# A change to a kernel

A Trainium2 kernel in Tile. Each change is traced through the code before it is run; then its result is given, and at the end why.

## The inputs

From the reference program:

~~~python
D_MODEL = 1024
BATCH = 1
SEQ = 256
DEPTH = 2
HEAD_DIM = 64
ATTN_SCALE = HEAD_DIM ** -0.5
SWA_HEADS = D_MODEL // 128
SWA_KV_HEADS = SWA_HEADS // 4
SWA_GROUP = SWA_HEADS // SWA_KV_HEADS
SWA_WINDOW = 128
SWA_BLOCK = 128
SC_WIDTH = D_MODEL // 2
SC_KSIZE = 3
MOBA_HEADS = D_MODEL // 128
MOBA_BLOCK = 256
MOBA_TOPK = 3
MOBA_QCHUNK = 32
N_ALIBI_HEADS = SWA_HEADS + MOBA_HEADS
FFN_HIDDEN = -(-8 * D_MODEL // (3 * 256)) * 256
ALPHA = (2 * DEPTH) ** 0.25
BETA = (8 * DEPTH) ** -0.25
LN_EPS = 1e-5
A_Q = SWA_HEADS * HEAD_DIM
A_KV = SWA_KV_HEADS * HEAD_DIM
C_QKV = MOBA_HEADS * HEAD_DIM
PROJ_SIZES = (A_Q, A_KV, A_KV,
              SC_WIDTH, SC_WIDTH, SC_WIDTH,
              C_QKV, C_QKV, C_QKV,
              D_MODEL, D_MODEL, D_MODEL)
PROJ_SPLITS = tuple(int(s) for s in np.cumsum(PROJ_SIZES)[:-1])
PROJ_WIDTH = int(sum(PROJ_SIZES))
CTX_LEN = 256
GRID_W = 64
EPS = 1e-6
HALF = 0.5
D_FF = 2816
N_ADA = 9
CONV_CH = 384
CONV_K = 31
N_HEADS = 8
def setup_inputs(seed=0):
    out = dict(first_inputs(seed))
    for name, value in second_inputs(seed + 1).items():
        if name != "x":
            out[name + "_2"] = value
    return out
def setup_inputs(seed=0):
    import zlib
    import numpy as np
    out = dict(_drawn_inputs(seed))
    spreads = {}
    factors = {'attn_sinks': 8.0,
     'ctx_2': 4.66,
     'g_ffn1_2': 8.0,
     'g_mix_2': 8.0,
     'b_dw_2': 32.433,
     'ln_g_conv_2': 46.503,
     'ln_b_conv_2': 51.507,
     'b_pw_conv_2': 32.049,
     'g_qnorm_2': 8.0,
     'w_uq_2': 2.749,
     'g_kvnorm_2': 8.0,
     'b_fourier_2': 31.445,
     'b_bgate_2': 24.105,
     'g_ffn2_2': 8.0,
     'g_final_2': 7.764}
    for name, (base, spread) in spreads.items():
        noise = np.random.default_rng([zlib.crc32(name.encode()), seed]).standard_normal(out[name].shape)
        drawn = base * np.exp(spread * noise) if base else spread * noise
        out[name] = jnp.asarray(drawn.astype(out[name].dtype))
    for name, factor in factors.items():
        out[name] = (out[name] * factor).astype(out[name].dtype)
    return out
~~~

## The kernel

This version passes the check below. Parts that the changes do not touch are left out, as marked.

~~~python
import contextlib
import math
import numpy as np
import concourse.bass as bass
import concourse.tile as tile
from concourse import mybir
from concourse.masks import make_identity
F32 = mybir.dt.float32
F32R = mybir.dt.float32r
BF16 = mybir.dt.bfloat16
I32 = mybir.dt.int32
AF = mybir.ActivationFunctionType
ALU = mybir.AluOpType
AX = mybir.AxisListType
PSUM = bass.MemoryType.PSUM
P = 128
D = 1024
KD = D // P
T = 256
DEPTH = 2
NHID = 22
ALPHA = (2 * DEPTH) ** 0.25
NADA = 72
ADA = [2.6, 9, 2.4, 1.35, 1.2, 15, 8]
CONV_RATE = [1, 4, 3, 3]
APART = 4
ATTN_START = [2, 2]
BIG = 1.0e30
GROUPS = [(0, 4), (4, 10), (10, 16), (16, 22)]
EARLY = [(0, 2), (2, 4), (4, 6), (6, 12)]
GROUPS_E = [(0, 4), (4, 8), (8, 12), (12, 17), (17, 22)]
PERM_HEADS = [0, 4, 1, 5, 2, 6, 3, 7]
A_Q, A_K, A_V, B_H, B_B, B_C, C_Q, C_K, C_V, G_A, G_B, G_C = 0, 4, 5, 6, 10, 14, 18, 22, 26, 30, 38, 46
W1_G1 = [A_K, A_V, A_Q, A_Q + 1, A_Q + 2, A_Q + 3, C_Q, C_Q + 1]
W1_G2 = [C_K, C_K + 1, C_Q + 2, C_K + 2, C_Q + 3, C_K + 3]
Z_A, Z_G, Z_CQ, Z_CKV, Z_KR, Z_F = 0, 3, 6, 9, 11, 12
W2_G1 = [Z_CKV, Z_CKV + 1, Z_KR, Z_CQ, Z_CQ + 1, Z_CQ + 2, Z_G, Z_A]
W2_G2 = [Z_G + 1, Z_A + 1, Z_G + 2, Z_A + 2]
BRANCHES = (2, 0, 1)
def _tiles(w):
    k, m = w.shape
    return w.reshape(k // P, P, m // P, P).transpose(0, 2, 1, 3)
def _chunks(blocks):
    a = np.concatenate(blocks, axis=0)
    n = a.shape[0]
    return a.reshape(n // 8, 8, P, P).transpose(0, 2, 1, 3).reshape(n // 8, P, 8 * P)
def _km(t, ms, ks=None):
    ks = range(t.shape[0]) if ks is None else ks
    return np.stack([t[k, m] for k in ks for m in ms])
def _mk(t, ms, ks=None):
    ks = range(t.shape[0]) if ks is None else ks
    return np.stack([t[k, m] for m in ms for k in ks])
def _wo(t):
    return np.concatenate([_km(t, range(4)), _mk(t, range(4, KD))])
# ... lines 55 to 57 left out
    def gu(hs):
        return np.stack([t[k, h] for h in hs for t in (tg, tu) for k in range(KD)])
    def down(hs):
        return _mk(td, range(KD), hs)
    g = [list(range(a, b)) for a, b in groups]
    for i in range(0, 4, outer):
        out.append(np.stack([t[k, h] for k in range(KD) for h in g[0][i:i + outer] for t in (tg, tu)]))
# ... lines 65 to 69 left out
def _head_cols(w, perm):
    k, m = w.shape
    return w.reshape(k, m // 64, 64)[:, perm].reshape(k, m)
def _rope_perm():
    return np.array([8, 9, 10, 11, 12, 13, 14, 15, 0, 1, 2, 3, 4, 5, 6, 7,
                     24, 25, 26, 27, 28, 29, 30, 31, 16, 17, 18, 19, 20, 21, 22, 23])
# ... lines 76 to 90 left out
        b.append(np.stack([x[k, m] for m in range(KD) for x in br for k in range(4)]))
# ... lines 92 to 122 left out
def _cols(v):
    return v.reshape(-1, P).T
# ... lines 125 to 128 left out
    parts, at, n = [], {}, 0
    def add(name, a):
        nonlocal n
        parts.append(a)
        at[name] = (n, a.shape[1])
        n += a.shape[1]
# ... lines 135 to 165 left out
    half = np.concatenate([np.cos(a2)[:, :P + 1], -np.sin(a2)[:, 1:P]], axis=1) * norm
    dft = np.concatenate([np.cos(a1), np.sin(a1), half[:P], half[P:]], axis=1)
    return dist, rope, dft.astype(np.float32)
class Weights:
    def __init__(self, kb, dram, ahead_split, ahead_load):
        self.kb, self.dram, self.n = kb, dram, dram.shape[0]
        self.loaded = self.split = self.pos = 0
        self.raw, self.parts = {}, {}
        self.ahead_split, self.ahead_load = ahead_split, ahead_load
        self.hold = None
        self.guard, self.guarded = None, range(0)
    def load(self, upto):
        kb = self.kb
        while self.loaded < min(upto, self.n):
            c = self.loaded
            m = 1 if c < 2 else min(kb.CPD, self.n - c)
            raw = kb.sb.tile([P, kb.CPD, 1024], F32, tag="raw", bufs=kb.NRAW, name=f"raw{c}")
            self.last_load = kb.nc.sync.dma_start(raw[:, :m, :], self.dram[c:c + m].rearrange("c p f -> p c f"))
            for j in range(m):
                self.raw[c + j] = raw[:, j, :]
            self.loaded += m
    def do_split(self, upto):
        kb = self.kb
        while self.split < min(upto, self.n):
# ... lines 190 to 192 left out
            hi = kb.sb.tile([P, 8, P], F32R, tag="wh", bufs=kb.NSPLIT, name=f"wh{c}")
            lo = kb.sb.tile([P, 8, P], F32R, tag="wl", bufs=kb.NSPLIT, name=f"wl{c}")
# ... lines 195 to 204 left out
    def catch_up(self):
        if self.split < self.pos + self.ahead_split:
            with self.kb.tc.issue_after(self.kb.last_root.ins):
                self.do_split(self.split + 1)
    def get(self):
        c = self.pos
        self.pos += 1
        self.load(c + 1 + self.ahead_load)
        self.do_split(c + 1 + self.ahead_split - (c == self.hold))
        return self.parts.pop(c)
class Kernel:
    NRAW, NSPLIT, NS, NADA, CPD = 6, 6, 45, 2, 1
    def __init__(self, tc, sb, ps, aps, vec_at):
        self.tc, self.nc, self.sb, self.ps = tc, tc.nc, sb, ps
        self.aps, self.vec_at = aps, vec_at
        self.n = 0
        self.sides = []
        self.last_root = None
        self.ticks = 0
        self.ada_jobs, self.ada_next = [], 0.0
        self.cur, self.cur_i = None, 8
    def act(self, out, in_, func, bias=0.0, scale=1.0, accum_out=None):
        kw = {}
        if not (isinstance(bias, float) and bias == 0.0):
            kw["bias"] = bias
        if not (isinstance(scale, float) and scale == 1.0):
            kw["scale"] = scale
        if accum_out is not None:
            kw["accum_out"] = accum_out
        return self.nc.scalar.activation(out, in_, func, **kw)
    def tt(self, out, a, b, op):
        self.nc.vector.tensor_tensor(out, a, b, op)
    def stt(self, out, a, s, b, op0, op1):
        return self.nc.vector.scalar_tensor_tensor(out, a, s, b, op0, op1)
    def ts(self, out, a, s1, s2, op0, op1=None):
        if op1 is None:
            self.nc.vector.tensor_scalar(out, a, s1, None, op0)
        else:
            self.nc.vector.tensor_scalar(out, a, s1, s2, op0, op1)
    def slot(self, name, r=False, shape=(P, 2, T)):
        self.n += 1
        return self.sb.tile(list(shape), F32R if r else F32, tag="s", bufs=self.NS, name=f"{name}_{self.n}")
    def nn(self):
        self.n += 1
        return self.n
    def small(self, name, n=2):
        self.n += 1
        return self.sb.tile([P, n], F32, tag="small", bufs=24, name=f"{name}_{self.n}")
    def bank(self, tag, name):
        self.n += 1
        return self.ps.tile([P, 2, T], F32, tag=tag, bufs={"mm": 4, "at": 2}.get(tag, 1), name=f"{name}_{self.n}")
    def vec(self, name, l=0):
        a, n = self.vec_at[(name, l)]
        return self.vecs[:, a:a + n]
    def after_root(self):
        return self.tc.issue_after(self.last_root.ins) if self.last_root else contextlib.nullcontext()
    def tick(self):
        self.ticks += 1
        if self.ada_jobs and self.ticks >= self.ada_next:
            self.ada_next += self.ada_jobs[0][1]
            self.ada_jobs.pop(0)[2]()
        with self.tc.issue_after(self.last_mm.ins):
            for s in list(self.sides):
                if next(s, "end") == "end":
                    self.sides.remove(s)
    def finish(self, side):
        if side in self.sides:
            self.sides.remove(side)
        for _ in side:
            pass
    def wtile(self):
        if self.cur_i == 8:
            if self.cur is not None:
                self.tick()
            self.cur, self.cur_i = self.w.get(), 0
        i = self.cur_i
        self.cur_i += 1
        return self.cur[0][:, i, :], self.cur[1][:, i, :]
    def wchunk(self):
        if self.cur is not None:
            self.tick()
        self.cur, self.cur_i = self.w.get(), 8
        return self.cur
    def mm(self, out, a, b, start, stop):
        return self.nc.tensor.matmul(out, a, b, start=start, stop=stop)
    def mm3(self, out, a, b, start, stop):
        self.mm(out, a[0], b[0], start, False)
        self.mm(out, a[0], b[1], False, False)
        self.last_mm = self.mm(out, a[1], b[0], False, stop)
    def split_pair(self, name, src, scale=1.0):
        hi = self.slot(name + "h", True)
        lo = self.slot(name + "l", True)
        self.split_into(hi, lo, src, scale)
        return hi, lo
    def split_into(self, hi, lo, src, scale=1.0):
        self.act(hi, src, AF.Copy, scale=scale)
        if scale == 1.0:
            self.tt(lo, src, hi.bitcast(F32), ALU.subtract)
        else:
            self.stt(lo, src, scale, hi.bitcast(F32), ALU.mult, ALU.subtract)
    def split_affine(self, hi, lo, src, bias):
        a = self.act(hi, src, AF.Identity, bias=bias)
        return a, self.stt(lo, src, bias, hi.bitcast(F32), ALU.add, ALU.subtract)
    def linear(self, nm, xs, ks, done, first_outer=0, name="mm"):
        i = 0
        if first_outer:
            banks = [self.bank("mm", name) for _ in range(first_outer // 2)]
            for kk, k in enumerate(ks):
                for m in range(first_outer):
                    w = self.wtile()
                    lastk = kk == len(ks) - 1
                    self.mm3(banks[m // 2][:, m % 2, :], w, xs[k], kk == 0 and m % 2 == 0, lastk and m % 2 == 1)
            for b in range(first_outer // 2):
                done(b, banks[b], 2)
            i = first_outer
        while i < nm:
            n = min(2, nm - i)
            bank = self.bank("mm", name)
            for j in range(n):
                for kk, k in enumerate(ks):
                    w = self.wtile()
                    self.mm3(bank[:, j, :], w, xs[k], kk == 0, kk == len(ks) - 1)
            done(i // 2, bank, n)
            i += n
    def linear_tiles(self, xs, ks, done, name="mm", outer=False, hold=False):
        if hold:
            self.w.hold = self.w.pos + -(-(KD * len(ks) - (8 - self.cur_i)) // 8) - 1
        if outer:
            banks = [self.bank("mm", name) for _ in range(2)]
            for kk, k in enumerate(ks):
                for m in range(4):
                    self.mm3(banks[m // 2][:, m % 2, :], self.wtile(), xs[k],
                             kk == 0 and m % 2 == 0, kk == len(ks) - 1 and m % 2 == 1)
            for m in range(4):
                done(m, banks[m // 2][:, m % 2, :])
        for m in range(4 if outer else 0, KD):
            if m % 2 == 0 or m >= KD - 2:
                bank = self.bank("mm", name)
            for kk, k in enumerate(ks):
                self.mm3(bank[:, m % 2, :], self.wtile(), xs[k], kk == 0, kk == len(ks) - 1)
            if m >= KD - 2:
                done(m, bank[:, m % 2, :])
            elif m % 2:
                for j in range(2):
                    done(m - 1 + j, bank[:, j, :])
    def rsqrt(self, nv, n=2, keep=False):
# ... lines 351 to 354 left out
        if keep:
            y = self.sb.tile([P, n], F32, tag="root", bufs=2, name=f"root_{self.nn()}")
        else:
            y = self.small("rs", n)
        def square():
            for j in range(n):
                self.stt(t[:, j:j + 1], nv[:, j:j + 1], y[:, j:j + 1], y[:, j:j + 1], ALU.mult, ALU.mult)
        self.ts(y.bitcast(I32), nv.bitcast(I32), -0.5, float(np.float32(magic)), ALU.mult, ALU.add)
        square()
        self.stt(w, t, 10 / 3 * s0 * s0, t, ALU.add, ALU.mult)
# ... lines 365 to 368 left out
    def colsum(self, parts, tag="st"):
        n = len(parts)
        bank = self.bank(tag, "cs")
        for b in range(2):
            for j, t in enumerate(parts):
                self.nc.tensor.transpose(bank[:, b, j * P:(j + 1) * P], t[:, b * P:(b + 1) * P], self.ident)
        out = self.small("cs")
        self.nc.vector.tensor_reduce(out, bank[:, :, :n * P], AX.X, ALU.add)
        return out
    def spread(self, out, v):
        for b in range(2):
            self.nc.tensor.transpose(out[:, b * P:(b + 1) * P], v[:, b:b + 1].to_broadcast([P, P]), self.ident)
    def setup(self):
        nc, sb = self.nc, self.sb
# ... lines 383 to 389 left out
        self.vecs = sb.tile([P, nv], F32, name="vecs")
        self.ident = sb.tile([P, P], F32, name="ident")
        self.ones768 = sb.tile([P, P], F32, name="ones768")
# ... lines 393 to 395 left out
        self.dist = sb.tile([P, 2, 384], F32, name="dist")
        nc.sync.dma_start(self.dist, a["dist"].rearrange("p (a b) -> p a b", a=2))
        self.rope = sb.tile([P, T], F32, name="rope")
        self.dft_h = sb.tile([P, 768], F32R, name="dft_h")
        self.dft_l = sb.tile([P, 768], F32R, name="dft_l")
        self.cb = sb.tile([P, 2, D], F32, name="cb")
        nc.sync.dma_start(self.cb[:, 0, :], a["c"].partition_broadcast(P))
        nc.sync.dma_start(self.cb[:, 1, :], a["c_ctx"].partition_broadcast(P))
        self.mods = sb.tile([P, DEPTH, 2, NADA], F32, name="mods")
        self.convpad = sb.tile([P, 3, T + 32], F32, name="convpad")
        nc.gpsimd.memset(self.convpad, 0.0)
        self.cpad = [sb.tile([P, T + 2], F32, name=f"cpad{j}") for j in range(2)]
        for j in range(2):
            nc.gpsimd.memset(self.cpad[j], 0.0)
    def setup_late(self):
        nc = self.nc
        nc.scalar.dma_start(self.rope, self.aps["rope"])
        d = [self.slot("dft") for _ in range(2)]
        for j in range(2):
            n = min(512, 768 - 512 * j)
            f = d[j].rearrange("p a b -> p (a b)")[:, :n]
            nc.scalar.dma_start(f, self.aps["dft"][:, 512 * j:512 * j + n])
            self.split_into(self.dft_h[:, 512 * j:512 * j + n], self.dft_l[:, 512 * j:512 * j + n], f)
    def ada_plan(self, l, lo, hi, every, wait=None):
        def job(c):
            def run():
                raw = self.sb.tile([P, 1024], F32, tag="ada", bufs=self.NADA, name=f"ada{l}_{c}")
                with self.tc.issue_after(self.w.last_load.ins):
                    self.nc.sync.dma_start(raw, self.aps["w_ada"][l, c])
                for s in range(2):
                    if s == 1 and l == DEPTH - 1 and c >= 40:
                        continue
                    junk = self.sb.tile([P, 1024], BF16, tag="junk", bufs=1, name=f"junk{l}_{c}_{s}")
                    with self.tc.issue_after(self.w.last_split.ins), self.after_root():
                        self.nc.vector.scalar_tensor_tensor(
                            junk, raw, 1.0, self.cb[:, s, :], ALU.mult, ALU.mult,
                            accum_out=self.mods[:, l, s, c:c + 1])
# ... lines 433 to 436 left out
            def silu():
                with self.tc.issue_after(self.w.last_hi.ins):
                    self.act(self.cb, self.cb, AF.Silu)
            self.ada_jobs.append(((0, 0), every, silu))
        self.ada_jobs += [((l, c), every, job(c)) for c in range(lo, hi)]
    def ada_flush(self, key):
        while self.ada_jobs and self.ada_jobs[0][0] < key:
            self.ada_jobs.pop(0)[2]()
    def ada_add(self, l, s, n0, n1):
        m = self.mods[:, l, s, n0:n1]
        self.tt(m, m, self.vec("b_ada_2", l)[:, n0:n1], ALU.add)
        return m
    def ada_ready(self, l, i):
        n0, n1 = 3 * i * KD, (3 * i + 2) * KD
        self.ada_flush((l, n1))
        for s in range(2):
            if l == DEPTH - 1 and s == 1 and n1 > 40:
                continue
            m = self.ada_add(l, s, n0, n1)
            self.mod[(s, "sh", i)] = m[:, :KD]
            am = self.sb.tile([P, KD], F32, tag=f"am{s}{i}", name=f"am{l}_{s}{i}")
            g = self.vec(("g_ffn1_2", "g_mix_2", "g_ffn2_2")[i], l)
            self.stt(am, m[:, KD:], 1.0, g, ALU.add, ALU.mult)
            self.amul[(s, i)] = am
    def ada_gate(self, l, i):
        n0, n1 = (3 * i + 2) * KD, (3 * i + 3) * KD
        self.ada_flush((l, n1))
        for s in range(2):
            if l == DEPTH - 1 and s == 1 and n1 > 40:
                continue
            gt = self.ada_add(l, s, n0, n1)
            if i != 1:
                hg = self.sb.tile([P, KD], F32, tag=f"hg{s}{i}", name=f"hg{l}_{s}{i}")
                self.ts(hg, gt, 0.5, None, ALU.mult)
                gt = hg
            self.hgt[(s, i)] = gt
    def layer_vectors(self, l):
        hb = self.sb.tile([P, 24], F32, tag="hbg", name=f"hbg{l}")
        self.ts(hb, self.vec("b_bgate_2", l), 0.5, None, ALU.mult)
        self.hbg = hb
        wd = self.sb.tile([P, 93], F32, tag="wdw", name=f"wdw{l}")
        self.ts(wd, self.vec("w_dw_2", l), 0.5, None, ALU.mult)
        self.wdw = wd
        lb = self.sb.tile([P, 3], F32, tag="hlb", name=f"hlb{l}")
        self.ts(lb, self.vec("ln_b_conv_2", l), 0.5, None, ALU.mult)
        self.hlb = lb
    def ffn_act(self, name, bank, tmp, j):
        t = tmp[:, j, :]
        self.act(t, bank[:, 0, :], AF.Silu)
        self.tt(t, t, bank[:, 1, :], ALU.mult)
    def ffn_single(self, name, xs, outer, add, before_last=lambda: None):
        mid = {}
        def gu(hs, first_outer=0):
            state = {}
            def done(i, bank, n):
                if i % 2 == 0:
                    state["t"] = self.slot(name + "m")
                self.ffn_act(name, bank, state["t"], i % 2)
                if i % 2 == 1:
                    hi, lo = self.split_pair(name + "mid", state["t"])
                    for j in range(2):
                        mid[hs[i - 1 + j]] = (hi[:, j, :], lo[:, j, :])
            self.linear(2 * len(hs), xs, range(KD), done, first_outer, name)
        def half(psum, k):
            w, x = self.wtile(), xs[k]
            wide = lambda: self.mm(psum.rearrange("p a b -> p (a b)"), w[0], x[2], k == 0, k == KD - 1)
            if k == 0:
                wide()
            self.last_mm = self.mm(psum[:, 0, :], w[1], x[0], False, False)
            if k:
                self.last_mm = wide()
        def gu_wide(hs):
            for i in range(len(hs)):
                if i % 2 == 0:
                    t, u = self.slot(name + "m"), self.slot(name + "u")
                for o in (t, u):
                    bank = self.bank("mm", name)
                    for k in range(KD):
                        half(bank, k)
                    self.act(o[:, i % 2, :], bank[:, 1, :], AF.Copy)
                    self.tt(o[:, i % 2, :], bank[:, 0, :], o[:, i % 2, :], ALU.add)
                self.act(t[:, i % 2, :], t[:, i % 2, :], AF.Silu)
                if i % 2:
                    self.tt(t, t, u, ALU.mult)
                    hi, lo = self.split_pair(name + "mid", t)
                    for j in range(2):
                        mid[hs[i - 1 + j]] = (hi[:, j, :], lo[:, j, :])
        def down(hs, last):
            self.linear_tiles(mid, hs, lambda m, psum: add(m, psum, last), name + "d")
        g = [list(range(a, b)) for a, b in GROUPS]
        if outer == 4:
            gu(g[0], 8)
        else:
            gu(g[0][:2], 4)
            gu(g[0][2:], 4)
        more = gu_wide if len(xs[0]) == 3 else gu
        more(g[1])
        down(g[0], False)
        more(g[2])
        down(g[1], False)
        more(g[3])
        before_last()
        down(g[2], False)
        down(g[3], True)
    def ffn_both(self, name, us, add, ctx_done=lambda: None):
        mid = {}
        def act(hs, i, bg, bu):
            t = self.slot(name + "m")
            self.act(t, bg, AF.Silu)
            self.tt(t, t, bu, ALU.mult)
            mid[hs[i]] = self.split_pair(name + "mid", t)
        def prod(out, w, x, start, stop):
            f = out.rearrange("p a b -> p (a b)")
            self.mm3(f, w, tuple(p.rearrange("p a b -> p (a b)") for p in x), start, stop)
        def gu_outer(hs):
            ws = []
            ts = [self.slot(name + "m") for _ in hs]
            for s in (1, 0):
                banks = [self.bank("mm", name) for _ in hs]
                n = 0
                for k in range(KD):
                    x = tuple(p[:, s, :] for p in us[k])
                    for m in range(2 * len(hs)):
                        if s == 1:
                            ws.append(self.wtile())
                        self.mm3(banks[m // 2][:, m % 2, :], ws[n], x,
                                 k == 0 and m % 2 == 0, k == KD - 1 and m % 2 == 1)
                        n += 1
                for i in range(len(hs)):
                    self.ffn_act(name, banks[i], ts[i], s)
            for i in range(len(hs)):
                mid[hs[i]] = self.split_pair(name + "mid", ts[i])
        def gu_outer_shared(hs):
            banks = [self.bank("mm", name) for _ in range(2 * len(hs))]
            for k in range(KD):
                for m in range(2 * len(hs)):
                    prod(banks[m], self.wtile(), us[k], k == 0, k == KD - 1)
            for i in range(len(hs)):
                act(hs, i, banks[2 * i], banks[2 * i + 1])
        def gu(hs):
            for i in range(len(hs)):
                b = [self.bank("mm", name) for _ in range(2)]
                for m in range(2):
                    for k in range(KD):
                        prod(b[m], self.wtile(), us[k], k == 0, k == KD - 1)
                act(hs, i, *b)
        def down(hs, last):
            apart = APART if last else KD
            for m in range(apart):
                b = self.bank("mm", name + "d")
                for j, k in enumerate(hs):
                    prod(b, self.wtile(), mid[k], j == 0, j == len(hs) - 1)
                for s in (1, 0):
                    add(s, m, b[:, s, :], last)
# ... lines 591 to 613 left out
    def early_chunks(self, n):
        a, b = EARLY[n]
        return 2 * (b - a)
    def early_tiles(self, n):
        a, b = EARLY[n]
        return [(self.sb.tile([P, 2, T], F32, tag="em", bufs=3, name=f"em_{self.nn()}"),
                 self.slot("emh", True), self.slot("eml", True)) for _ in range(a, b, 2)]
    def ffn_early(self, n, tiles):
        hs = list(range(*EARLY[n]))
        if not hs:
            return
        def done(i, bank, _):
            t, hi, lo = tiles[i // 2]
            self.ffn_act("e", bank, t, i % 2)
            if i % 2 == 1:
                self.split_into(hi, lo, t)
                for j in range(2):
                    self.early[hs[i - 1 + j]] = (hi[:, j, :], lo[:, j, :])
        self.linear(2 * len(hs), self.uc, range(KD), done, 0, "e")
    def ffn_rest(self, name, us, uc, add, ctx_done):
        mid = {}, self.early
        xs = us, uc
        state = [{}, {}]
        def act(s, h, bank):
            st = state[s]
            if h % 2 == 0:
                st["t"] = self.slot(name + "m")
            self.ffn_act(name, bank, st["t"], h % 2)
            if h % 2 == 1:
                hi, lo = self.split_pair(name + "mid", st["t"])
                for j in range(2):
                    mid[s][h - 1 + j] = (hi[:, j, :], lo[:, j, :])
        def gu(hs):
            for h in hs:
                ss = (0,) if h < EARLY[-1][1] else (0, 1)
                banks = [self.bank("mm", name) for _ in ss]
                for m in range(2):
                    for k in range(KD):
                        w = self.wtile()
                        for s in ss:
                            self.mm3(banks[s][:, m, :], w, xs[s][k], k == 0, k == KD - 1)
                for s in ss:
                    act(s, h, banks[s])
# ... lines 657 to 689 left out
    def layer_norm_begin(self):
        self.ln = {"r": [self.slot("r") for _ in range(4)]}
    def layer_norm_add(self, m, psum, scale_x):
        ln = self.ln
        d = ln["r"][m // 2][:, m % 2, :]
# ... lines 695 to 761 left out
        scale = 0.125
# ... lines 763 to 784 left out
        ps, pts = {}, {}
        n = len(heads) // 2
        def turn(i):
            z = ps.pop(i)
            pt = self.bank("st", "pt").rearrange("p a b -> p (a b)")[:, :384]
            for c in range(3):
                self.nc.tensor.transpose(pt[:, c * P:(c + 1) * P], z[:, c * P:(c + 1) * P], self.ident)
            t = self.slot("pts").rearrange("p a b -> p (a b)")[:, :384]
            self.act(t, pt, AF.Copy)
            pts[i] = t
# ... lines 795 to 821 left out
    def mixer1(self, l, xs, xa):
        ka, va, qa, kc, qc = None, None, {}, {}, {}
        keep = {}
        def g1(i, bank, n):
            t = self.slot("qk")
            if i % 2:
                self.act(t, bank, AF.Copy)
            else:
                self.nc.vector.tensor_copy(t, bank)
            for j in range(2):
                keep[W1_G1[2 * i + j]] = t[:, j, :]
        self.linear(8, xs, range(KD), g1, 8, "g1")
        vt = self.bank("st", "vt")
        v_a = self.slot("va")
        for b in range(2):
            self.nc.tensor.transpose(vt[:, 0, b * P:(b + 1) * P], keep[A_V][:, b * P:(b + 1) * P], self.ident)
        self.act(v_a[:, 0, :], vt[:, 0, :], AF.Copy)
        vs = [v_a[:, 0, b * P:(b + 1) * P] for b in range(2)]
        ya = [[self.slot("yah", True) for _ in range(2)], [self.slot("yal", True) for _ in range(2)]]
        heads = []
        for j in range(4):
# ... lines 843 to 846 left out
        def g2(i, bank, n):
            t = self.slot("qk")
            if i % 2:
                self.act(t, bank, AF.Copy)
            else:
                self.nc.vector.tensor_copy(t, bank)
            for j in range(2):
                keep[W1_G2[2 * i + j]] = t[:, j, :]
        self.linear(6, xs, range(KD), g2, 0, "g2")
        banks = [self.bank("mm", "cv") for _ in range(2)]
        for k in range(0, KD, 2):
# ... lines 858 to 868 left out
        for tb in range(2):
            self.act(vc[tb], banks[tb], AF.Copy)
        vcs = [t.rearrange("p a b -> p (a b)") for t in vc]
        yc = [[self.slot("ych", True) for _ in range(2)], [self.slot("ycl", True) for _ in range(2)]]
        heads = [(h, h // 2, 64 * (h % 2), h // 2, 64 * h, h // 2, 64 * (h % 2)) for h in range(8)]
        side_c = self.attn1(1, l, heads, [keep[C_Q + j] for j in range(4)],
# ... lines 875 to 879 left out
        def conv(j, h, c, b):
            hs = self.slot("bh")
            self.act(hs[:, 0, :], h, AF.Copy)
            u = self.cpad[j % 2]
            self.tt(u[:, 2:], hs[:, 0, :], c, ALU.mult)
            if j % 2 == 0:
                st["y"] = self.slot("yb")
            y = st["y"][:, j % 2, :]
            self.ts(y, u[:, 2:], cw[:, 8 + j:9 + j], None, ALU.mult)
            self.stt(y, u[:, 1:T + 1], cw[:, 4 + j:5 + j], y, ALU.mult, ALU.add)
            self.stt(y, u[:, 0:T], cw[:, j:j + 1], y, ALU.mult, ALU.add)
            self.tt(y, y, b, ALU.mult)
            if j % 2 == 1:
                hi, lo = self.split_pair("yb", st["y"])
                yb[0].append(hi)
                yb[1].append(lo)
        got = []
        def gb(i, bank, n):
            got.extend(bank[:, j, :] for j in range(2))
            while len(got) >= 3:
                conv(st.setdefault("j", 0), *got[:3])
                st["j"] += 1
                del got[:3]
        self.linear(12, xs, range(KD), gb, 0, "b")
        gates = []
        def gg(i, bank, n):
            t = self.slot("gate")
            self.act(t, bank, AF.Tanh, scale=0.5)
            gates.append(t)
        self.linear(24, xs, range(KD), gg, 0, "g")
        self.finish(side_a)
        self.finish(side_c)
        xs.clear()
        if l == 0:
            self.first_side = self.ctx_first()
            self.sides.append(self.first_side)
        ops = {}
        for b, y in enumerate((ya, yb, yc)):
            for k in range(4):
                ops[4 * b + k] = (y[0][k // 2][:, k % 2, :], y[1][k // 2][:, k % 2, :])
        ms, parts = [], []
        cur = {}
        def br(i, bank):
            g = gates[i]
            self.stt(g, g, 1.0, bank, ALU.add, ALU.mult)
            parts.extend(g[:, j, :] for j in range(2))
            while len(parts) >= 3:
                m = len(ms)
                if m % 2 == 0:
                    cur["t"] = self.slot("mg")
                t = cur["t"][:, m % 2, :]
# ... lines 931 to 938 left out
        for i in range(12):
            bank = self.bank("mm", "br")
            for j in range(2):
                b = (2 * i + j) % 3
                for k in range(4):
                    self.mm3(bank[:, j, :], self.wtile(), ops[4 * b + k], k == 0, k == 3)
            br(i, bank)
        self.layer_norm_begin()
        self.linear_tiles(ms, range(KD), lambda m, psum: self.layer_norm_add(m, psum, xa[m // 2][:, m % 2, :]), "wo",
                          True)
    def block1(self):
        xs, xa = [], []
        for j in range(4):
            hi, lo = self.slot("xh", True), self.slot("xl", True)
            a = self.act(hi, self.xs_raw[j], AF.Copy)
            self.tt(lo, self.xs_raw[j], hi.bitcast(F32), ALU.subtract)
            if j == 0:
# ... lines 956 to 963 left out
        for l in range(DEPTH):
# ... lines 965 to 971 left out
            self.layer_norm_begin()
            def add(m, psum, last, xa=xa):
                x = xa[m // 2][:, m % 2, :]
                if last:
                    self.layer_norm_add(m, psum, x)
                else:
                    self.tt(x, x, psum, ALU.add)
            last = l == DEPTH - 1
            def before_last():
                if last:
                    self.ada_gate(0, 0)
# ... lines 983 to 990 left out
    def rms_begin(self, s):
        self.rms[s] = {"n": 0}
# ... lines 993 to 1005 left out
    def rms_spread(self, y, tag="pv"):
        b = self.bank(tag, "rsb")[:, 0, :]
        self.spread(b, y)
        return b
    def rms_root(self, s, nfeat, eps=1e-6, keep=False):
        r = self.rms.pop(s)
        st = self.colsum([r[x] for x in ("q", "last") if x in r])
        v = self.small("v")
        self.ts(v, st, -1.0 / nfeat, -eps, ALU.mult, ALU.add)
        return self.rsqrt(v, keep=keep)
    def ada_apply(self, s, i, h, b, hi, lo, ks=range(KD)):
        am, sh = self.amul[(s, i)], self.mod[(s, "sh", i)]
        for k in ks:
            t = self.sb.tile([P, T], F32, tag="an", bufs=3, name=f"an_{self.nn()}")
            self.stt(t, h[k // 2][:, k % 2, :], am[:, k:k + 1], b, ALU.mult, ALU.mult)
            self.split_affine(hi[k], lo[k], t, sh[:, k:k + 1])
            if k:
                self.w.catch_up()
    def rms_all(self, s):
        self.rms_begin(s)
        for k in range(KD):
            self.rms_add(s, self.h[s][k // 2][:, k % 2, :], k == KD - 1)
    def pair_operands(self, name):
        hs = [self.slot(name + "h", True) for _ in range(4)]
        ls = [self.slot(name + "l", True) for _ in range(4)]
        return [t[:, j, :] for t in hs for j in range(2)], [t[:, j, :] for t in ls for j in range(2)]
    def both_operands(self, name):
        hs = [self.slot(name + "h", True) for _ in range(KD)]
        ls = [self.slot(name + "l", True) for _ in range(KD)]
        return hs, ls
    def ffn2_add(self, i, h, track):
        def add(s, m, psum, last):
            x = h[s][m // 2][:, m % 2, :]
            self.stt(x, psum, self.hgt[(s, i)][:, m:m + 1], x, ALU.mult, ALU.add)
            if last and s in track:
                self.rms_add(s, x, m == KD - 1)
        return add
    def low_norm(self, name, src, nk, g, nfeat, key):
        self.rms[key] = {"n": 0}
        for k in range(nk):
            self.rms_add(key, src[k], k == nk - 1)
        yield
        y = self.rms_root(key, nfeat)
        yield
        b = self.rms_spread(y)
        out = []
        for k in range(nk):
            if k % 2 == 0:
                hi, lo = self.slot(name + "h", True), self.slot(name + "l", True)
            t = self.slot(name + "t")
            self.stt(t[:, 0, :], src[k], g[:, k:k + 1], b, ALU.mult, ALU.mult)
# ... lines 1057 to 1060 left out
    def copy(self, i, out, in_):
        if i % 2:
            self.act(out, in_, AF.Copy)
        else:
            self.nc.vector.tensor_copy(out, in_)
    def token_products(self, banks, xs, first, last):
        wh, wl = self.wchunk()
        for k, x in enumerate(xs):
            for tb, bank in enumerate(banks):
                o = bank.rearrange("p a b -> p (a b)")
                xh, xl = (t[:, tb * P:(tb + 1) * P] for t in x)
                rh, rl = (w[:, 4 * k:4 * k + 4, :].rearrange("p a b -> p (a b)") for w in (wh, wl))
                self.mm(o, xh, rh, first and k == 0, False)
                self.mm(o, xh, rl, False, False)
                self.last_mm = self.mm(o, xl, rh, False, last and k == 1)
    def kv_values(self, xs):
        wh, wl = self.wchunk()
        v = []
        for tb in range(2):
# ... lines 1080 to 1087 left out
            t = self.slot("v2")
            self.act(t, bank, AF.Copy)
            v.append(t.rearrange("p a b -> p (a b)"))
        return v
    def key_rope(self, src, kt, lat):
        if lat:
            r = self.slot("kr")
            self.rope_rows(r[:, 0:1, :], src)
            src = r
        for t in kt:
            self.act(t[64:96, :, :], src[64:96, 0:1, :].to_broadcast([32, 2, T]), AF.Copy)
    def rope_rows(self, out, src):
        n = src.shape[1]
        c = self.rope[64:96, :].unsqueeze(1).to_broadcast([32, n, T])
        s = self.rope[96:128, :].unsqueeze(1).to_broadcast([32, n, T])
        t = self.slot("rp")
        self.tt(t[64:96, :n, :], src[96:128, :, :], s, ALU.mult)
        self.tt(out[64:96, :, :], src[64:96, :, :], c, ALU.mult)
        self.tt(out[64:96, :, :], out[64:96, :, :], t[64:96, :n, :], ALU.add)
    def key_nope(self, j, psum, kt):
        self.act(kt[j][0:64, 0, :], psum[0:64, :], AF.Copy)
        self.act(kt[j][0:64, 1, :], psum[64:128, :], AF.Copy)
    def attn2(self, q, keys, vals, out, first):
        nk = len(keys)
        scale = 96.0 ** -0.5
        n = 8
        ps, pts = {}, {}
        pv = None
        def turn(i):
            p = ps.pop(i)
            pt = self.bank("st", "pt2").rearrange("p a b -> p (a b)")[:, :nk * T]
            for c in range(2 * nk):
                self.nc.tensor.transpose(pt[:, c * P:(c + 1) * P], p[:, c * P:(c + 1) * P], self.ident)
            t = self.slot("pts2").rearrange("p a b -> p (a b)")[:, :nk * T]
            self.act(t, pt, AF.Copy)
            pts[i] = t
# ... lines 1124 to 1212 left out
    def fourier_side(self, z, out):
# ... lines 1214 to 1226 left out
        for pair, y in enumerate(ys):
# ... lines 1228 to 1240 left out
            yield
    def mixer2(self, l, s, us, h, kctx, vctx, before_out, after_first=lambda: None):
        lat = s == 0
        src = {}
        state = {}
        ready, conv = [], []
        def conv_in(j, tg, ta):
            t = self.slot("tg")
            ready.append(j)
            self.act(t[:, 0, :], tg, AF.Tanh, scale=0.5)
            self.stt(self.convpad[:, j, 16:16 + T], t[:, 0, :], 1.0, ta, ALU.add, ALU.mult)
        kt = [self.slot("kt") for _ in range(4)]
        def g1(i, bank, n):
            if i < 3:
                t = self.slot("lowf")
                self.act(t, bank, AF.Copy)
                for j in range(2):
                    src[W2_G1[2 * i + j]] = t[:, j, :]
                if i == 1:
                    state["kr"] = t
            else:
                conv_in(0, bank[:, 0, :], bank[:, 1, :])
# ... lines 1263 to 1272 left out
        def g2(i, bank, n):
            conv_in(i + 1, bank[:, 0, :], bank[:, 1, :])
# ... lines 1275 to 1286 left out
        at = [[self.slot("ath", True) for _ in range(2)], [self.slot("atl", True) for _ in range(2)]]
# ... lines 1288 to 1310 left out
        gates = []
        def gg(i, bank, n):
            t = self.slot("gate2")
            for j in range(2):
                c = BRANCHES[i // 4] * KD + 2 * (i % 4) + j
                self.act(t[:, j, :], bank[:, j, :], AF.Tanh, bias=self.hbg[:, c:c + 1], scale=0.5)
            gates.append(t)
# ... lines 1318 to 1346 left out
        gates.clear()
        def wo(m, psum):
            x = h[m // 2][:, m % 2, :]
            self.stt(x, psum, self.hgt[(s, 1)][:, m:m + 1], x, ALU.mult, ALU.add)
            self.rms_add(s, x, m == KD - 1)
# ... lines 1352 to 1359 left out
        return kt, vs
    def ctx_keys(self, l, us):
        kt = [self.slot("ktc") for _ in range(4)]
        src, vs = [], []
        def done(i, bank, n):
            t = self.slot("lowc")
            self.copy(i, t[:, :n, :], bank[:, :n, :])
            src.append(t)
# ... lines 1368 to 1375 left out
        def rest():
            self.finish(side)
            xs = self.lows.pop("ckvc")
            vs.extend(self.kv_values(xs))
            for hp in range(4):
                b = self.bank("mm", "knc")
                for k in range(2):
                    self.mm3(b[:, 0, :], self.wtile(), xs[k], k == 0, k == 1)
                self.key_nope(hp, b[:, 0, :], kt)
        return kt, vs, rest
    def load_ctx(self):
        h = [self.slot("hc") for _ in range(4)]
        for j in range(4):
            self.nc.sync.dma_start(h[j], self.aps["ctx"][:, 2 * j:2 * j + 2, :])
        return h
# ... lines 1391 to 1396 left out
        hi, lo = self.pair_operands("w")
# ... lines 1398 to 1413 left out
    def root_side(self, s):
        yield
        yield
        self.roots[s] = self.rms_root(s, D, keep=True)
        yield
    def h_root(self, s):
        return self.rms_spread(self.roots.pop(s) if s in self.roots else self.rms_root(s, D))
    def norm_both(self, s, i):
        self.ada_apply(s, i, self.h[s], self.h_root(s), *([t[:, s, :] for t in x] for x in self.u))
    def normed(self, s, i):
        hi, lo = self.pair_operands("w")
        self.ada_apply(s, i, self.h[s], self.h_root(s), hi, lo)
        return list(zip(hi, lo))
    def block2(self, h_lat):
        self.h = [h_lat, None]
        h = self.h
        self.roots = {}
        for l in range(DEPTH):
            last = l == DEPTH - 1
            got = {}
            if l == 0:
                self.rms_all(0)
                us = self.normed(0, 0)
                self.ffn_early(3, self.et)
                h[1] = self.load_ctx()
            else:
                self.norm_both(0, 0)
                us = list(zip(*self.u))
                self.u = None
            for s in range(2):
# ... lines 1444 to 1447 left out
            def ctx_done():
                self.ada_ready(l, 1)
                got["c"] = self.normed(1, 1)
            if l == 0:
                uc, self.uc = self.uc, None
                self.ffn_rest(f"a{l}", us, uc, self.ffn2_add(0, h, (0, 1)), ctx_done)
                self.early = None
            else:
                self.ffn_both(f"a{l}", us, self.ffn2_add(0, h, (0, 1)), ctx_done)
            del us
            self.layer_vectors(l)
            def lat_norm():
                got["x"] = self.normed(0, 1)
            if not last:
                self.sides.append(self.root_side(0))
                kctx, vctx = self.mixer2(l, 1, got.pop("c"), h[1], None, None, lat_norm)
                rest = lambda: None
            else:
                lat_norm()
                kctx, vctx, rest = self.ctx_keys(l, got.pop("c"))
            def ctx_norm():
                self.u = self.both_operands("u")
                self.norm_both(1, 2)
            if not last:
                self.sides.append(self.root_side(1))
            self.mixer2(l, 0, got.pop("x"), h[0], kctx, vctx, (lambda: None) if last else ctx_norm, rest)
            del kctx, vctx, rest
            if not last:
                self.ada_plan(1, 0, 24, ADA[2])
                self.norm_both(0, 2)
                us = list(zip(*self.u))
                self.u = None
                def next_ctx():
                    self.ada_ready(1, 0)
                    self.u = self.both_operands("u")
                    self.norm_both(1, 0)
                for s in range(2):
                    self.rms_begin(s)
                self.ffn_both(f"b{l}", us, self.ffn2_add(2, h, (0, 1)), next_ctx)
                del us
            else:
                us = self.normed(0, 2)
                add = self.ffn2_add(2, h, (0,))
                self.rms_begin(0)
                self.ffn_single("c", us, 2, lambda m, psum, last: add(0, m, psum, last))
        y = self.rms_root(0, D)
        g = self.vec("g_final_2", 0)
        banks = [[self.bank("mm", "tr") for _ in range(2)] for _ in range(2)]
        for k in range(KD):
            if k % 2 == 0:
                t = self.slot("hg")
            self.act(t[:, k % 2, :], h[0][k // 2][:, k % 2, :], AF.Copy, scale=g[:, k:k + 1])
            for b in range(2):
                o = banks[b][k // 4].rearrange("p a b -> p (a b)")[:, (k % 4) * P:(k % 4 + 1) * P]
                self.nc.tensor.transpose(o, t[:, k % 2, b * P:(b + 1) * P], self.ident)
        for j in range(2):
            for b in range(2):
                t = self.slot("out")
                if b:
                    self.act(t, banks[b][j], AF.Copy, scale=y[:, b:b + 1])
                else:
                    self.ts(t, banks[b][j], y[:, b:b + 1], None, ALU.mult)
                self.nc.sync.dma_start(self.aps["out"][b * P:(b + 1) * P, j * 512:(j + 1) * 512],
                                       t.rearrange("p a b -> p (a b)"))
def build(tc, aps, vec_at):
    with tc.tile_pool(name="sb", bufs=1) as sb, tc.tile_pool(name="ps", bufs=1, space=PSUM) as ps:
        kb = Kernel(tc, sb, ps, aps, vec_at)
        kb.setup()
        kb.ada_plan(0, 0, 16, ADA[0], ADA[6])
        h = kb.block1()
        kb.block2(h)
def _feature_major(a):
    return np.ascontiguousarray(a.T.reshape(KD, P, T).transpose(1, 0, 2))
def kernel(**inputs):
# ... lines 1522 to 1542 left out
    for name, a in arrays.items():
        aps[name[3:-5]] = nc.dram_tensor(name, a.shape, mybir.dt.from_np(a.dtype), kind="ExternalInput").ap()
    aps["out"] = nc.dram_tensor("out_0_dram", (T, D), F32, kind="ExternalOutput").ap()
# ... lines 1546 to 1551 left out
~~~

## The check

Each version is built for the chip and then run in the instruction-level simulator with its race detector on. The run must end, and the outputs must be finite and agree with the reference within bounds. A version can fail by a data race, a semaphore race, a deadlock, NaN or inf, wrong values, a read of memory that it has not written, or a refusal by the build. The simulator fills memory that was never written with NaN and refuses most reads of bytes that still belong to an earlier tile. Tile gives a tile its slot at its first write; tiles of one tag take their slots in the order in which the code first writes them, while other ready work may be reordered; a deadlock over slots is found when the kernel is built.

## Change 1, to the kernel above

~~~diff
--- before.py
+++ after.py
@@ -326,6 +326,19 @@
                     self.mm3(bank[:, j, :], w, xs[k], kk == 0, kk == len(ks) - 1)
             done(i // 2, bank, n)
             i += n
+    def wide_tile(self, out, xs, name):
+        bank = self.bank("mm", name)
+        def wide(k):
+            self.last_mm = self.mm(bank.rearrange("p a b -> p (a b)"), w[0], xs[k][2], k == 0, k == KD - 1)
+        for k in range(KD):
+            w = self.wtile()
+            if k == 0:
+                wide(k)
+            self.last_mm = self.mm(bank[:, 0, :], w[1], xs[k][0], False, False)
+            if k:
+                wide(k)
+        self.act(out, bank[:, 1, :], AF.Copy)
+        self.tt(out, bank[:, 0, :], out, ALU.add)
     def linear_tiles(self, xs, ks, done, name="mm", outer=False, hold=False):
         if hold:
             self.w.hold = self.w.pos + -(-(KD * len(ks) - (8 - self.cur_i)) // 8) - 1
@@ -497,24 +510,12 @@
                     for j in range(2):
                         mid[hs[i - 1 + j]] = (hi[:, j, :], lo[:, j, :])
             self.linear(2 * len(hs), xs, range(KD), done, first_outer, name)
-        def half(psum, k):
-            w, x = self.wtile(), xs[k]
-            wide = lambda: self.mm(psum.rearrange("p a b -> p (a b)"), w[0], x[2], k == 0, k == KD - 1)
-            if k == 0:
-                wide()
-            self.last_mm = self.mm(psum[:, 0, :], w[1], x[0], False, False)
-            if k:
-                self.last_mm = wide()
         def gu_wide(hs):
             for i in range(len(hs)):
                 if i % 2 == 0:
                     t, u = self.slot(name + "m"), self.slot(name + "u")
                 for o in (t, u):
-                    bank = self.bank("mm", name)
-                    for k in range(KD):
-                        half(bank, k)
-                    self.act(o[:, i % 2, :], bank[:, 1, :], AF.Copy)
-                    self.tt(o[:, i % 2, :], bank[:, 0, :], o[:, i % 2, :], ALU.add)
+                    self.wide_tile(o[:, i % 2, :], xs, name)
                 self.act(t[:, i % 2, :], t[:, i % 2, :], AF.Silu)
                 if i % 2:
                     self.tt(t, t, u, ALU.mult)
@@ -906,7 +907,15 @@
             t = self.slot("gate")
             self.act(t, bank, AF.Tanh, scale=0.5)
             gates.append(t)
-        self.linear(24, xs, range(KD), gg, 0, "g")
+        if len(xs[0]) == 3:
+            for i in range(12):
+                t = self.slot("gate")
+                for j in range(2):
+                    self.wide_tile(t[:, j, :], xs, "g")
+                self.act(t, t, AF.Tanh, scale=0.5)
+                gates.append(t)
+        else:
+            self.linear(24, xs, range(KD), gg, 0, "g")
         self.finish(side_a)
         self.finish(side_c)
         xs.clear()
@@ -1029,6 +1038,9 @@
         hs = [self.slot(name + "h", True) for _ in range(4)]
         ls = [self.slot(name + "l", True) for _ in range(4)]
         return [t[:, j, :] for t in hs for j in range(2)], [t[:, j, :] for t in ls for j in range(2)]
+    def wide_operands(self, name):
+        ts = [self.slot(name, True) for _ in range(KD)]
+        return [t[:, 0, :] for t in ts], [t[:, 1, :] for t in ts], [t.rearrange("p a b -> p (a b)") for t in ts]
     def both_operands(self, name):
         hs = [self.slot(name + "h", True) for _ in range(KD)]
         ls = [self.slot(name + "l", True) for _ in range(KD)]
@@ -1486,7 +1498,9 @@
                 self.ffn_both(f"b{l}", us, self.ffn2_add(2, h, (0, 1)), next_ctx)
                 del us
             else:
-                us = self.normed(0, 2)
+                hi, lo, both = self.wide_operands("w2")
+                self.ada_apply(0, 2, h[0], self.h_root(0), hi, lo)
+                us = list(zip(hi, lo, both))
                 add = self.ffn2_add(2, h, (0,))
                 self.rms_begin(0)
                 self.ffn_single("c", us, 2, lambda m, psum, last: add(0, m, psum, last))
~~~

### Trace

1. Hunks in order.
 - New `wide_tile`: takes one "mm" bank ([128, 2, 256] fp32, 2 KiB), eight weight tiles and 16 matmuls, then an ACT copy and a DVE add into `out`.
 - `gu_wide`: `half` goes, and its body is replaced by `self.wide_tile(o[:, i % 2, :], xs, name)`.
 - `mixer1` gates: if `len(xs[0]) == 3`, 12 "gate" slots (tag "s") are each filled by two `wide_tile` calls plus an in-place Tanh; otherwise the old `linear(24, ...)`.
 - New `wide_operands`: eight F32R "s" slots, returned as views of half 0, half 1 and the flattened 512 columns.
 - `block2`, last layer: `normed(0, 2)` becomes `wide_operands` plus `ada_apply`, so `ffn_single("c", ...)` receives 3-tuples.

2. Closure variables in `wide_tile`. `wide` is defined before `w` exists. Is `w` bound when it is used? `w = self.wtile()` runs first in each trip and `wide(k)` is called afterwards, within the same trip, so the cell holds the current pair. `bank` and `xs` are bound on entry. Closed.

3. Matmul flags, by hand.
 - k=0: `wide(0)` has start=True and writes all 512 columns, clearing the bank's bits and overwriting. Then `w[1]` times `xs[0][0]` goes into `bank[:, 0, :]` with start=False and adds to columns 0..255.
 - k=3: the narrow product adds to half 0, then the wide one adds to both halves.
 - k=7: narrow, then wide with stop=True.
 - No other group opens in that bank, because a "mm" tile is a whole bank. The PSUM page of the Trainium skill states that a matmul without `first_mm` adds where the bit is set, and the k=0 wide set every column in use.
 - Half 0 holds Wh·xh + Wl·xh and half 1 holds Wh·xl. These are the three products of `mm3`.

4. Evacuation. `self.act(out, bank[:, 1, :], AF.Copy)` writes `out`; `self.tt(out, bank[:, 0, :], out, ALU.add)` reads it. Could ACT and DVE read the bank together and collide? The add reads `out`, which the copy writes, so Tile's dependency orders DVE after ACT. The add has one PSUM input and one SBUF input, which respects the limit of one PSUM tensor. In-place output equals its input element for element. The next tenant's wide(0) waits for the bank's release after both readers. Legal.

5. `gu_wide` after the edit. For i=0: slots `t`, `u`; `t[:, 0, :]` receives the gate product and `u[:, 0, :]` the up product; Silu on `t`. For i=1: half 1 of both, then `tt(t, t, u)` reads all halves written. Groups passed to it have six entries each, so pairs complete. The removed `half` had the same calls in the same order; only the first `last_mm` assignment is added, and the narrow matmul replaces it immediately. No wait disappears.

6. Gates in `mixer1`, counts. Weight tiles: 12·2·8 = 192; the old `linear(24)` took 24·8 = 192, with m outer and k inner. Trip i=0 covers m=0,1; i=6 covers 12,13; i=11 covers 22,23. The stream order is unchanged, so the packed weights still match. `gates` ends with 12 tiles, and `br(i, bank)` reads `gates[i]`. The old act was Tanh(0.5·bank); the new one is Tanh(0.5·t) on the summed value. Both halves are written before `self.act(t, t, ...)`.

7. Are the 3-tuples of `mixer1` what `wide_tile` expects? Where `block1` makes them is in lines left out. The existing `ffn_single` uses the same element `x[2]` as a 512-column operand alongside `x[0]` as the high part. Layer 0 begins with printed `hi, lo` slots; if those stay pairs, the else branch runs. `xs.clear()` comes after the gates, so operands stay live throughout.

8. Slot order for "gate". Formerly the first write came after both tiles' matmuls; now the j=0 copy makes it, one weight chunk earlier. A tick falls between, and `side_a` or `side_c` may write "s" tiles there. Could 45 slots be exceeded? Known live ones: xs 8, xa 4, ya 4, yb 4, yc 4, plus gates up to 12, giving 36, and attention temporaries together with any attention inputs still in use. The hold is one slot earlier at alternate ticks. After the last gate the totals equal the old ones, and remaining side work then runs in `finish` with all 12 gates live, in both versions. Whether a mid-loop peak rises past 45 depends on the omitted parts of attn1, so no full sum can be formed. This remains a small doubt.

9. PSUM supply. Each gate pair now uses two banks instead of one, taken successively. Each is released after its ACT and DVE reads, before any further demand on it; no `done` holds one. Four "mm" banks rotate without a cycle.

10. `wide_operands` in `block2`. Slot shape is (128, 2, 256) F32R, so the flattened view is 512 contiguous columns with hi first, lo second. `ada_apply` for k=0..7 writes `hi[k]` by ACT and `lo[k]` by DVE through `split_affine`; `lo` reads `hi.bitcast(F32)`, written just before. Thus `both[k]` is fully written before any wide read. Are slots added? `pair_operands` had 4+4; this has 8, so the count is equal.

11. `ffn_single("c", us, 2, ...)`: `gu(g[0][:2], 4)` and `gu(g[0][2:], 4)` go through `linear`, whose `mm3` uses b[0], b[1] only, so a 3-tuple is fine. Then `more = gu_wide` for g[1], g[2], g[3]. For each h, `linear` took gate tiles k=0..7, then up tiles; `gu_wide` takes the same, matching the packer's `for h in hs for t in (tg, tu) for k`. Slots if all stayed: h 8, us 8, mid 22, t and u 2, giving 40, which leaves room under 45 for the rms scratch.

12. Weighing. Arithmetic, weight order, bank flags and operand coverage all close. The riskiest new access is the wide read of `both[k]` across the hi and lo halves, closed by `split_affine(hi[k], lo[k], ...)` writing both. The residue is slot pressure from the earlier gate write, which nothing printed turns into a deadlock. The forecast is a pass.

Verdict before the run: it passes the check (chance of passing: 85 in 100).

### Result

The version deadlocked.

~~~text
DeadlockException: Deadlock detected!
Tile hbg1_26137 (needed by I-26138, InstTensorScalarPtr from kernel.py::241) is waiting for a slot of tag 'hbg' of pool 'sb' (bufs=1); all of that tag's slots are held by hbg0_14808.
Tile wdw1_26139 (needed by I-26140, InstTensorScalarPtr from kernel.py::241) is waiting for a slot of tag 'wdw' of pool 'sb' (bufs=1); all of that tag's slots are held by wdw0_14810.
Tile hlb1_26141 (needed by I-26142, InstTensorScalarPtr from kernel.py::241) is waiting for a slot of tag 'hlb' of pool 'sb' (bufs=1); all of that tag's slots are held by hlb0_14812.
Tile gate_685_7532 (needed by I-7556, InstActivation from kernel.py::234) is waiting for a slot of tag 's' of pool 'sb' (bufs=45); all of that tag's slots are held by emh_307_3210, emh_445_5449, eml_308_3211, eml_446_5450, gate_658_7064, gate_661_7116, gate_664_7168, gate_667_7220, gate_670_7272, gate_673_7324, gate_676_7376, gate_679_7428, gate_682_7480, r_330_3424, r_331_3425, r_332_3426, r_333_3427, wh_234_2405, wh_235_2406, wh_236_2407, wh_237_2408, wl_238_2409, wl_239_2410, wl_240_2411, wl_241_2412, x2_458_5489, x2_459_5495, x2_460_5501, x2_461_5507, x2_462_5513, x2_463_5519, x2_464_5525, [cut]
Tile g_692_7637 (needed by I-7644, InstMatmult from kernel.py::289) is waiting for a slot of tag 'mm' of pool 'ps' (bufs=4); all of that tag's slots are held by g_686_7533, g_687_7558, g_689_7585, g_690_7610.
Tile wh206_7691 (needed by I-7693, InstActivation from kernel.py::234) is waiting for a slot of tag 'wh' of pool 'sb' (bufs=6); all of that tag's slots are held by wh200_7536, wh201_7561, wh202_7588, wh203_7613, wh204_7640, wh205_7665.
Tile raw212_7826 (needed by I-7827, InstDMACopy from kernel.py::183) is waiting for a slot of tag 'raw' of pool 'sb' (bufs=6); all of that tag's slots are held by raw206_7638, raw207_7663, raw208_7689, raw209_7721, raw210_7756, raw211_7794.
If the tiles on a line above must be live at the same time, raise bufs= for their tag or give some of them another tag.
[cut]
~~~

## Trying a fix

Step 8 left this fault as a small doubt. `gate_685` is the tenth gate. Tag 's' is full: nine gates, emh/eml 4, wh/wl 8, r 4 and seven x2 are shown; the cut 13 are likely one more x2 and twelve of ya, yb and yc. Old banks stored three finished gate pairs until `xs` retired. Now `g_686`, `g_687`, `g_689` and `g_690` store two pairs, so `g_692` cannot start and the x2 tiles never retire. The wh206, raw212, hbg1, wdw1 and hlb1 waits queue behind. Three gates need storage outside 's'; tag 'em' has three same-sized buffers, likely idle here, so every gate stays wide.

~~~diff
--- before.py
+++ after.py
@@ -910,5 +910,8 @@
         if len(xs[0]) == 3:
             for i in range(12):
-                t = self.slot("gate")
+                if i < 9:
+                    t = self.slot("gate")
+                else:
+                    t = self.sb.tile([P, 2, T], F32, tag="em", bufs=3, name=f"gate_{self.nn()}")
                 for j in range(2):
                     self.wide_tile(t[:, j, :], xs, "g")
~~~

Nine gates fit the 45 slots, as the message shows, and the last three use the three 'em' buffers. Their banks can then drain, the last matmul can run, and the x2 tiles release. Tag 'em' adds no space because its shape and bufs=3 stay the same. The new risk is an early tile still live, or one written between the gates and `br`, in left-out code. The rebuilt last feed-forward is a smaller risk, as the deadlock may have hidden a fault there. A pass is likely. Chance of passing: 84 in 100.

The patched version passed the check.

The run confirms that the deadlock is gone with all twelve gates still wide; the patched version was not run on a chip. The patch cures the fault and keeps the whole change, but gives up the 'em' buffers to three gates until `br` uses them. That those buffers are free there was a guess at left-out lines, and the pass shows only that the build and the simulator accept this order.

## Why change 1 failed

Step 9 let the banks rotate without asking whether their copies could run. With the `x2` operands live, twelve gates ask for 48 "s" slots against `NS` = 45: the 45 held in the message, with nine gates among them, and three more. So the last three must wait elsewhere until the last gate matmul.

Before the change, `self.linear(24, xs, range(KD), gg, 0, "g")` put two tiles in one bank. Three pairs took three of the four "mm" banks and one stayed spare. `wide_tile` takes a whole bank per tile, so three pairs ask for six. The rule comes from `bufs={"mm": 4, "at": 2}`, `NS` and the message.

On a chip. The build stops while the instructions are being ordered, so no program exists and nothing reaches a chip.

The trace in hindsight. Step 9 is the false step: "Each is released after its ACT and DVE reads, before any further demand on it" and "Four "mm" banks rotate without a cycle." It assumed that the ACT copy can always run, though that copy is the gate's first write and needs an "s" slot.

Step 8 asked about slots but counted 36 with 12 gates, leaving out the `emh`/`eml` and `wh_`/`wl_` tiles. Most of the code that calls for them at this point is left out; `self.first_side = self.ctx_first()`, `early_tiles` and `hi, lo = self.pair_operands("w")` are the printed signs of them. `EARLY` begins (0, 2), (2, 4), and `early_tiles` gives one `emh` and one `eml` for each: 4. `pair_operands("w")` adds 8. Step 8 looked at an earlier first write and at side ticks; the doubled bank use decides.

Step 8's "After the last gate the totals equal the old ones" misses that the new loop cannot reach its last gate. Step 12's "nothing printed turns into a deadlock" repeats the error of step 9, because the printed loop and the four "mm" banks do so once the slots run out. The weight counts of step 6, the flags of step 3 and the 40 of step 11 recount correctly.

To carry over. When a change makes each result occupy more PSUM banks, add up the slots of the destination tag; if they overflow while the matmul operands hold slots of that same tag, check that all remaining results fit in the banks so that the last matmul can run and free those operands.
